# A change to a kernel

A Trainium2 kernel in Tile. Each change is traced through the code before it is run; then its result is given, and at the end why.

## The inputs

From the reference program:

~~~python
D_MODEL = 1024
BATCH = 1
SEQ = 512
DEPTH = 1
DEC_BATCH = 1
DEC_SEQ = 64
PAST_LEN = 128
CHUNK = 64
Q_BLOCK = 128
ROPE_THETA = 10000.0
NORM_EPS = 1e-6
NEG_INF = -1e30
MIX_WIDTH = D_MODEL
DIFF_HEADS = 4
DIFF_HEAD_DIM = 64
DIFF_WIDTH = DIFF_HEADS * 2 * DIFF_HEAD_DIM
MLA_HEADS = 4
MLA_Q_LORA = 256
MLA_KV_LORA = 128
MLA_NOPE = 128
MLA_ROPE = 64
MLA_V = 128
MLA_WIDTH = MLA_HEADS * MLA_V
MLA_SCALE = (MLA_NOPE + MLA_ROPE) ** -0.5
OFF_DQ = 0
OFF_DK = OFF_DQ + DIFF_WIDTH
OFF_DV = OFF_DK + DIFF_WIDTH
OFF_CQ = OFF_DV + DIFF_WIDTH
OFF_CKV = OFF_CQ + MLA_Q_LORA
OFF_KR = OFF_CKV + MLA_KV_LORA
IN_COLS = OFF_KR + MLA_ROPE
D_FF = 2816
CONV_W = 3
kernel_name = "hymba_diff_mla_convffn_stream_step"
_drawn_inputs = setup_inputs
def setup_inputs(seed: int = 0) -> dict:
    key = jax.random.key(seed)
    ks = jax.random.split(key, 32)
    f32 = jnp.float32
    def nrm(k, shape, scale=1.0):
        return jax.random.normal(k, shape, f32) * scale
    def gain(k, shape):
        return 1.0 + 0.05 * jax.random.normal(k, shape, f32)
    return {
        "x_prompt": nrm(ks[0], (BATCH, SEQ, D_MODEL)),
        "x_sample": nrm(ks[1], (DEC_BATCH, DEC_SEQ, D_MODEL)),
        "cache_diff_k": nrm(ks[2], (DEPTH, DEC_BATCH, PAST_LEN, DIFF_HEADS, 2, DIFF_HEAD_DIM)),
        "cache_diff_v": nrm(ks[3], (DEPTH, DEC_BATCH, PAST_LEN, DIFF_HEADS, 2 * DIFF_HEAD_DIM)),
        "cache_mla_ckv": nrm(ks[4], (DEPTH, DEC_BATCH, PAST_LEN, MLA_KV_LORA)),
        "cache_mla_krope": nrm(ks[5], (DEPTH, DEC_BATCH, PAST_LEN, MLA_ROPE)),
        "state_conv": nrm(ks[6], (DEPTH, DEC_BATCH, CONV_W - 1, D_FF)),
        "g_attn": gain(ks[7], (DEPTH, D_MODEL)),
        "w_in": nrm(ks[8], (DEPTH, D_MODEL, IN_COLS), D_MODEL ** -0.5),
        "lambda_q1": nrm(ks[9], (DEPTH, DIFF_HEAD_DIM), 0.1),
        "lambda_k1": nrm(ks[10], (DEPTH, DIFF_HEAD_DIM), 0.1),
        "lambda_q2": nrm(ks[11], (DEPTH, DIFF_HEAD_DIM), 0.1),
        "lambda_k2": nrm(ks[12], (DEPTH, DIFF_HEAD_DIM), 0.1),
        "g_diff_sub": gain(ks[13], (DEPTH, 2 * DIFF_HEAD_DIM)),
        "g_q_lora": gain(ks[14], (DEPTH, MLA_Q_LORA)),
        "w_q_b": nrm(ks[15], (DEPTH, MLA_Q_LORA, MLA_HEADS * (MLA_NOPE + MLA_ROPE)), MLA_Q_LORA ** -0.5),
        "g_kv_lora": gain(ks[16], (DEPTH, MLA_KV_LORA)),
        "w_kv_b": nrm(ks[17], (DEPTH, MLA_KV_LORA, MLA_HEADS * (MLA_NOPE + MLA_V)), MLA_KV_LORA ** -0.5),
        "w_out": nrm(ks[18], (DEPTH, MIX_WIDTH, D_MODEL), MIX_WIDTH ** -0.5),
        "g_ffn": gain(ks[19], (DEPTH, D_MODEL)),
        "w_up": nrm(ks[20], (DEPTH, D_MODEL, 2 * D_FF), D_MODEL ** -0.5),
        "w_conv": nrm(ks[21], (DEPTH, CONV_W, D_FF), CONV_W ** -0.5),
        "b_conv": nrm(ks[22], (DEPTH, D_FF), 0.01),
        "w_down": nrm(ks[23], (DEPTH, D_FF, D_MODEL), D_FF ** -0.5),
        "g_final": gain(ks[24], (D_MODEL,)),
    }
def setup_inputs(seed=0):
    import zlib
    import numpy as np
    out = dict(_drawn_inputs(seed))
    spreads = {}
    factors = {'lambda_q1': 18.539,
     'lambda_k1': 36.357,
     'g_q_lora': 8.0,
     'b_conv': 8.0,
     'lambda_q2': 8.0,
     'lambda_k2': 8.0}
    for name, (base, spread) in spreads.items():
        noise = np.random.default_rng([zlib.crc32(name.encode()), seed]).standard_normal(out[name].shape)
        drawn = base * np.exp(spread * noise) if base else spread * noise
        out[name] = __import__('jax').numpy.asarray(drawn.astype(out[name].dtype))
    for name, factor in factors.items():
        out[name] = (out[name] * factor).astype(out[name].dtype)
    return out
~~~

## The kernel

This version passes the check below.

~~~python
import math
from contextlib import ExitStack
import numpy as np
import concourse.bacc as bacc
import concourse.bass as bass
import concourse.tile as tile
from concourse import mybir
from concourse._compat import with_exitstack
from concourse.bass_utils import run_bass_kernel_spmd
F32 = mybir.dt.float32
F32R = mybir.dt.float32r
AF = mybir.ActivationFunctionType
ALU = mybir.AluOpType
AX = mybir.AxisListType
P = 128
D = 1024
KD = D // P
SEQ = 512
DEC = 64
PAST = 128
T = SEQ + DEC
TK = SEQ + PAST + DEC
HEADS = 4
DFF = 2816
NJ = DFF // P
CHUNK = 64
EPS = 1e-6
NEG = -1e30
LAM0 = 0.8 - 0.6 * math.exp(0.0)
MSCALE = 192.0 ** -0.5
DSCALE = 64.0 ** -0.5
GRP = ((0, 256), (256, 320))
SEGS = (4, 4, 4, 3, 3, 4)
V_GA, V_GF, V_GO = 0, 8, 16
V_GQ, V_GKV, V_GS = 24, 26, 27
V_CW, V_CB, V_ST = 28, 94, 116
V_LAM = 160
V_N = 160 + 256
@with_exitstack
def stream_step(ctx: ExitStack, tc: tile.TileContext, i, o):
    nc = tc.nc
    sb = ctx.enter_context(tc.tile_pool(name="sb", bufs=1))
    ps = ctx.enter_context(tc.tile_pool(name="ps", bufs=1, space=bass.MemoryType.PSUM))
    PS_BUFS = {"acc": 2, "S": 4, "T": 1, "O": 1}
    def psum(tag, name):
        return ps.tile([P, 512], F32, tag=tag, bufs=PS_BUFS[tag], name=name)
    def tmp(name, shape=(P, 580), tag="t", bufs=4, dt=F32):
        return sb.tile(list(shape), dt, tag=tag, bufs=bufs, name=name)
    def small(name, n, tag="sm"):
        return sb.tile([P, n], F32, tag=tag, bufs=16 if tag == "sm" else 8, name=name)
    def tt(out, a, b, op, eng=None):
        (eng or nc.vector).tensor_tensor(out=out, in0=a, in1=b, op=op)
    def stt(out, a, s, b, op0, op1):
        nc.vector.scalar_tensor_tensor(out=out, in0=a, scalar=s, in1=b, op0=op0, op1=op1)
    def split(hi, lo, src, eng=None):
        nc.scalar.copy(out=hi, in_=src)
        tt(lo, src, hi.bitcast(F32), ALU.subtract, eng)
    class Weights:
        def __init__(self, src, n, name):
            self.raw = sb.tile([P, 1024], F32, tag="wraw", bufs=3, name=name + "r")
            nc.sync.dma_start(out=self.raw[:, :n], in_=src)
            self.n = n
            self.name = name
            self.hi = self.lo = None
        def split(self, eng=None):
            n = self.n
            self.hi = sb.tile([P, 1024], F32R, tag="whi", bufs=4, name=self.name + "h")
            self.lo = sb.tile([P, 1024], F32R, tag="wlo", bufs=4, name=self.name + "l")
            split(self.hi[:, :n], self.lo[:, :n], self.raw[:, :n], eng)
            return self
    def mm3(out, w, wcols, x, xcols, k, first, last):
        wh, wl = w.hi[:, wcols], w.lo[:, wcols]
        xh, xl = x[0][k][:, xcols], x[1][k][:, xcols]
        nc.tensor.matmul(out, lhsT=wh, rhs=xh, start=first, stop=False)
        nc.tensor.matmul(out, lhsT=wh, rhs=xl, start=False, stop=False)
        nc.tensor.matmul(out, lhsT=wl, rhs=xh, start=False, stop=last)
    def gemm(out, w, woff, x, ks, xcols, m=P):
        for n, k in enumerate(ks):
            mm3(out, w, slice(woff + n * m, woff + (n + 1) * m), x, xcols, k,
                n == 0, n == len(ks) - 1)
    def quarters(name, dt=F32R):
        tiles = [sb.tile([P, 4, T], dt, tag="X", bufs=4, name=f"{name}{n}") for n in range(2)]
        return [tiles[k // 4][:, k % 4] for k in range(KD)], tiles
    vec = sb.tile([P, V_N], F32, tag="vec", name="vec")
    nc.sync.dma_start(out=vec, in_=i["vec"])
    ident = sb.tile([P, P], F32, tag="ident", name="ident")
    ones = sb.tile([P, P], F32, tag="ones", name="ones")
    mhalf = sb.tile([P, 1], F32, tag="mhalf", name="mhalf")
    nc.vector.memset(ones, 1.0)
    nc.vector.memset(mhalf, -0.5)
    def rsqrt_small(out, ms):
        tt(out, ms, mhalf[:ms.shape[0]].broadcast_to(list(ms.shape)), ALU.pow, nc.gpsimd)
    def norm_cols(sqs, cn, n, tag="acc", out=None):
        nt = (cn + P - 1) // P
        pc = psum(tag, "ncol")
        for t in range(nt):
            w = min(P, cn - t * P)
            for m, sq in enumerate(sqs):
                nc.tensor.matmul(pc[:w, t:t + 1], lhsT=sq[:, t * P:t * P + w], rhs=ones[:, 0:1],
                                 start=(m == 0), stop=(m == len(sqs) - 1))
        return norm_tail(pc, cn, n, out)
    def norm_tail(pc, cn, n, out=None):
        nt = (cn + P - 1) // P
        full = cn // P
        ms = small("ms", nt, "sn")
        if full < nt:
            nc.gpsimd.memset(ms[:, full:nt], 1.0)
            nc.vector.tensor_scalar(out=ms[:cn - full * P, full:nt], in0=pc[:cn - full * P, full:nt],
                                    scalar1=1.0 / n, scalar2=EPS, op0=ALU.mult, op1=ALU.add)
        nc.vector.tensor_scalar(out=ms[:, :full], in0=pc[:, :full], scalar1=1.0 / n, scalar2=EPS,
                                op0=ALU.mult, op1=ALU.add)
        rc = out if out is not None else small("rc", nt, "sn")
        rsqrt_small(rc[:, :nt], ms)
        return rc
    def spread(rc, c0, cn, tag="acc"):
        nt = (cn + P - 1) // P
        diag = tmp("diag", (P, 3, P), tag="ob", bufs=3)
        tt(diag[:, :nt, :], ident.unsqueeze(1).broadcast_to([P, nt, P]),
           rc[:, c0 // P:c0 // P + nt].unsqueeze(2).broadcast_to([P, nt, P]), ALU.mult)
        pb = psum(tag, "rbc")
        nc.tensor.matmul(pb[:, :cn], lhsT=ones, rhs=diag.rearrange("p a b -> p (a b)")[:, :cn],
                         start=True, stop=True)
        return pb
    warm = small("warm", 1)
    nc.scalar.activation(out=warm, in_=ones[:, 0:1], func=AF.Exp)
    (xh, xht), (xl, xlt) = quarters("xh"), quarters("xl")
    X = (xh, xl)
    xraw = sb.tile([P, KD, T], F32, tag="X3", name="xraw")
    w_k = []
    for k in range(KD):
        nc.sync.dma_start(out=xraw[:, k, :], in_=i["xT"][:, k, :])
        if k in (0, 3):
            w_k.append(Weights(i["w_in"][len(w_k)], 1024, f"wk{k}"))
    w_q = [Weights(i["w_in"][2], 1024, "wq0")]
    nc.sync.dma_start(out=ident, in_=i["ident"])
    sqt = sb.tile([P, KD, T], F32, tag="M", bufs=2, name="sqt")
    for k in range(KD):
        g = vec[:, V_GA + k:V_GA + k + 1]
        nc.scalar.activation(out=xh[k], in_=xraw[:, k, :], func=AF.Copy, scale=g)
        stt(xl[k], xraw[:, k, :], g, xh[k].bitcast(F32), ALU.mult, ALU.subtract)
        if k in (0, 3):
            w_k[k // 3].split()
        if k % 2 == 0:
            nc.scalar.activation(out=sqt[:, k, :], in_=xraw[:, k, :], func=AF.Square)
        else:
            tt(sqt[:, k, :], xraw[:, k, :], xraw[:, k, :], ALU.mult, nc.gpsimd)
            tt(sqt[:, k - 1, :], sqt[:, k - 1, :], sqt[:, k, :], ALU.add)
    cs = []
    for name in ("cos", "sin"):
        raw = tmp(name)
        nc.sync.dma_start(out=raw[:, :T], in_=i[name])
        cs.append(raw)
    w_q[0].split()
    w_q.append(Weights(i["w_in"][3], 1024, "wq1").split(nc.gpsimd))
    r_col = sb.tile([P, 5], F32, tag="rcol", name="r_col")
    norm_cols([sqt[:, k, :] for k in range(0, KD, 2)], T, D, "O", r_col)
    r_bc = sb.tile([P, T], F32, tag="r", name="r_bc")
    tabs = [tmp(name + "r", tag="rtab", bufs=2) for name in ("cos", "sin")]
    for c0, cn in GRP:
        pb = spread(r_col, c0, cn, "S")
        for n in range(2):
            tt(tabs[n][:, c0:c0 + cn], cs[n][:, c0:c0 + cn], pb[:, :cn], ALU.mult)
        nc.scalar.copy(out=r_bc[:, c0:c0 + cn], in_=pb[:, :cn])
    lv = vec[:, V_LAM:V_LAM + 256].rearrange("p (a b d) -> p a b d", a=2, b=2)
    lprod = tmp("lprod", (P, 2, 64), tag="rd", bufs=2)
    tt(lprod, lv[:, :, 0, :], lv[:, :, 1, :], ALU.mult)
    lsum = small("lsum", 2)
    nc.vector.tensor_reduce(out=lsum, in_=lprod, axis=AX.X, op=ALU.add)
    lexp = small("lexp", 2)
    nc.scalar.activation(out=lexp, in_=lsum, func=AF.Exp)
    nlam = sb.tile([P, 1], F32, tag="nlam", name="nlam")
    tt(nlam, lexp[:, 1:2], lexp[:, 0:1], ALU.subtract)
    nc.vector.tensor_scalar(out=nlam, in0=nlam, scalar1=-LAM0, scalar2=None, op0=ALU.add)
    gsub = sb.tile([P, 1], F32, tag="gsub", name="gsub")
    nc.vector.tensor_scalar(out=gsub, in0=vec[:, V_GS:V_GS + 1], scalar1=1.0 - LAM0, scalar2=None,
                            op0=ALU.mult)
    qkT = sb.tile([P, HEADS, T + TK], F32, tag="X3", name="qkT")
    qT = qkT[:, :, :T]
    kT = qkT[:, :, T:]
    vd = sb.tile([P, 6, 512], F32, tag="vd", name="vd")
    nc.sync.dma_start(out=kT[:, :, SEQ:SEQ + PAST], in_=i["c_dk"])
    nc.sync.dma_start(out=vd[:, 4, :], in_=i["c_dv"])
    def rope_evac(pa, c0, cn, ctab, stab, scale):
        out = []
        for tab in (ctab, stab):
            pr = tmp("pr", (P, 320), tag="rp", bufs=4)
            if scale is None:
                tt(pr[:, :cn], pa[:, :cn], tab[:, c0:c0 + cn], ALU.mult)
            else:
                stt(pr[:, :cn], pa[:, :cn], scale, tab[:, c0:c0 + cn], ALU.mult, ALU.mult)
            out.append(pr)
        return out
    def rope_pair(ws, x, ks, ctab, stab, stA, stB, scale, tags=("acc", "acc")):
        for g, (c0, cn) in enumerate(GRP):
            prods = []
            for n in range(2):
                acc = psum(tags[g], f"rp{n}")
                gemm(acc[:, :cn], ws[n], 0 if ws[0] is not ws[1] else n * len(ks) * P, x, ks,
                     slice(c0, c0 + cn))
                prods.append(rope_evac(acc, c0, cn, ctab, stab, scale))
            (ac, as_), (bc, bs) = prods
            tt(stA[:, c0:c0 + cn], ac[:, :cn], bs[:, :cn], ALU.subtract)
            tt(stB[:, c0:c0 + cn], bc[:, :cn], as_[:, :cn], ALU.add)
    def qk_pair(ws, pair, is_k, tags=("acc", "acc")):
        st = [tmp(f"st{n}") for n in range(2)]
        rope_pair(ws, X, range(KD), tabs[0], tabs[1], st[0], st[1], None if is_k else DSCALE, tags)
        for n in range(2):
            for hm in range(4):
                h, m = 2 * pair + hm // 2, hm % 2
                rows = slice(64 * m + 32 * n, 64 * m + 32 * n + 32)
                src = st[n][32 * hm:32 * hm + 32, :]
                if is_k:
                    nc.sync.dma_start(out=kT[rows, h, 0:SEQ], in_=src[:, 0:SEQ])
                    nc.sync.dma_start(out=kT[rows, h, SEQ + PAST:TK], in_=src[:, SEQ:T])
                else:
                    nc.sync.dma_start(out=qT[rows, h, :], in_=src[:, :T])
            if is_k:
                nc.sync.dma_start(out=o["kd"][2 * pair + n], in_=st[n][:, :T])
    def load_pair(idx):
        return [Weights(i["w_in"][idx + n], 1024, f"wi{idx + n}").split() for n in range(2)]
    qk_pair(w_k, 0, True, ("acc", "S"))
    qk_pair(w_q, 0, False, ("T", "acc"))
    lat = sb.tile([P, 2 * (2 * T + TK)], F32R, tag="M", bufs=2, name="lat")
    cq = lat[:, :4 * T].rearrange("p (s k t) -> p s k t", s=2, k=2)
    ckv = lat[:, 4 * T:].rearrange("p (s t) -> p s t", s=2)
    CQ = tuple([cq[:, n, k] for k in range(2)] for n in range(2))
    def latent(ws, n, gcol, outs, store):
        raws = []
        for w in ws:
            c = tmp("lc")
            for c0, cn in GRP:
                acc = psum("acc", "lacc")
                gemm(acc[:, :cn], w, 0, X, range(KD), slice(c0, c0 + cn))
                tt(c[:, c0:c0 + cn], acc[:, :cn], r_bc[:, c0:c0 + cn], ALU.mult)
            raws.append(c)
        for c0, cn in GRP:
            sqs = []
            for m, c in enumerate(raws):
                sq = tmp("lsq", (P, 320), tag="rp", bufs=4)
                nc.scalar.activation(out=sq[:, :cn], in_=c[:, c0:c0 + cn], func=AF.Square)
                sqs.append(sq)
            pb = spread(norm_cols(sqs, cn, n, "O"), 0, cn, "O")
            for m, c in enumerate(raws):
                stt(c[:, c0:c0 + cn], c[:, c0:c0 + cn], vec[:, gcol + m:gcol + m + 1], pb[:, :cn],
                    ALU.mult, ALU.mult)
        for m, c in enumerate(raws):
            for hi, lo, src in outs(m, c):
                split(hi, lo, src)
            if store is not None:
                nc.sync.dma_start(out=store, in_=c[:, :T])
    latent([Weights(i["w_in"][8 + n], 1024, f"wcq{n}").split() for n in range(2)], 256, V_GQ,
           lambda m, c: [(cq[:, 0, m, :], cq[:, 1, m, :], c[:, :T])], None)
    latent([Weights(i["w_in"][10], 1024, "wckv").split()], 128, V_GKV,
           lambda m, c: [(ckv[:, 0, 0:SEQ], ckv[:, 1, 0:SEQ], c[:, 0:SEQ]),
                         (ckv[:, 0, SEQ + PAST:TK], ckv[:, 1, SEQ + PAST:TK], c[:, SEQ:T])], o["ckv"])
    cc = tmp("cc", (P, P), tag="rd", bufs=2)
    nc.sync.dma_start(out=cc, in_=i["c_ckv"])
    split(ckv[:, 0, SEQ:SEQ + PAST], ckv[:, 1, SEQ:SEQ + PAST], cc)
    wv = [Weights(i["w_v"][n], 1024, f"wv{n}").split() for n in range(4)]
    xs = sb.tile([P, KD, P], F32R, tag="xs", name="xs")
    for n in range(2):
        nc.vector.tensor_copy(out=xs[:, 4 * n:4 * n + 4, 0:DEC], in_=xht[n][:, :, SEQ:T])
        nc.vector.tensor_copy(out=xs[:, 4 * n:4 * n + 4, DEC:P], in_=xlt[n][:, :, SEQ:T])
    for t in range(5):
        acc = psum("acc", "pv")
        for k in range(KD):
            wh = wv[k // 2].hi[:, (k % 2) * 512:(k % 2) * 512 + 512]
            wl = wv[k // 2].lo[:, (k % 2) * 512:(k % 2) * 512 + 512]
            a = xs[:, k, :] if t == 4 else xh[k][:, t * P:(t + 1) * P]
            nc.tensor.matmul(acc, lhsT=a, rhs=wh, start=(k == 0), stop=False)
            nc.tensor.matmul(acc, lhsT=a, rhs=wl, start=False, stop=(t == 4 and k == KD - 1))
            if t < 4:
                nc.tensor.matmul(acc, lhsT=xl[k][:, t * P:(t + 1) * P], rhs=wh, start=False,
                                 stop=(k == KD - 1))
        if t < 4:
            nc.scalar.activation(out=vd[:, t, :], in_=acc, func=AF.Copy, scale=r_col[:, t:t + 1])
        else:
            dst = vd[:DEC, 5, :]
            nc.scalar.copy(out=dst, in_=acc[DEC:P])
            tt(dst, dst, acc[:DEC], ALU.add)
            nc.scalar.activation(out=dst, in_=dst, func=AF.Copy, scale=r_col[:DEC, 4:5])
    nc.sync.dma_start(out=o["vp"], in_=vd[:, 0:4, :])
    nc.sync.dma_start(out=o["vs"], in_=vd[:DEC, 5, :])
    mixd = sb.tile([P, 2, HEADS, T], F32R, tag="M", bufs=2, name="mixd")
    def softmax(S, nk, masked, sums, name):
        m = sums.shape[1]
        Sv = S[:, :m * nk].rearrange("p (m k) -> p m k", m=m)
        if masked:
            nc.vector.memset(Sv[0:64, :, nk - 64:nk], NEG)
        nmax = small("nmax", 2)
        nc.vector.tensor_reduce(out=nmax[:, :m], in_=Sv, axis=AX.X, op=ALU.max, negate=True)
        ps_ = []
        for n in range(m):
            p = sb.tile([P, 512], F32, tag="P", bufs=4, name=name)
            nc.scalar.activation(out=p[:, :nk], in_=Sv[:, n], func=AF.Exp, bias=nmax[:, n:n + 1],
                                 accum_out=sums[:, n:n + 1])
            ps_.append(p)
        return ps_
    def transposed(a, nk, name):
        pt_ps = psum("T", "tp")
        pt = sb.tile([P, 512], F32, tag="PT", bufs=3, name=name)
        nb = (nk + P - 1) // P
        for n in range(nb):
            w = min(P, nk - n * P)
            nc.tensor.transpose(out=pt_ps[:w, n * P:n * P + P], in_=a[:, n * P:n * P + w],
                                identity=ident)
        full = nk // P * P
        nc.scalar.copy(out=pt[:, :full], in_=pt_ps[:, :full])
        if full < nk:
            nc.scalar.copy(out=pt[:nk - full, full:full + P], in_=pt_ps[:nk - full, full:full + P])
        return pt
    def diff_probs(score, nk, masked, sums):
        pr = []
        for m in range(2):
            S = psum("S", "S")
            score(S[:, :nk], m)
            pr += softmax(S, nk, masked, sums[:, m:m + 1], "p")
        p0, p1 = pr
        c1 = small("c1", 2)
        nc.vector.reciprocal(out=c1[:, 0:1], in_=sums[:, 1:2])
        stt(c1[:, 1:2], sums[:, 0:1], nlam, c1[:, 0:1], ALU.mult, ALU.mult)
        stt(p0[:, :nk], p1[:, :nk], c1[:, 1:2], p0[:, :nk], ALU.mult, ALU.add)
        return transposed(p0, nk, "aT")
    def diff_block(h, b, sums):
        nk = P * (b + 1)
        def score(S, m):
            nc.tensor.matmul(S, lhsT=qT[64 * m:64 * m + 64, h, b * P:(b + 1) * P],
                             rhs=kT[64 * m:64 * m + 64, h, 0:nk], start=True, stop=True)
        return diff_probs(score, nk, True, sums)
    def diff_sample(pair, sums):
        nk = PAST + DEC
        def score(S, m):
            for e in range(2):
                h = 2 * pair + e
                nc.tensor.matmul(S[64 * e:64 * e + 64], lhsT=qT[64 * m:64 * m + 64, h, SEQ:T],
                                 rhs=kT[64 * m:64 * m + 64, h, SEQ:TK], start=True, stop=True)
        return diff_probs(score, nk, False, sums)
    def av_block(O, ocols, v, h, b, pt):
        for n in range(b + 1):
            nc.tensor.matmul(O[:, ocols], lhsT=v[:, n, h * P:(h + 1) * P], rhs=pt[:, n * P:(n + 1) * P],
                             start=(n == 0), stop=(n == b))
    def av_sample(O, ocols, v, h, pt):
        e = h % 2
        nc.tensor.matmul(O[:, ocols], lhsT=v[:, 4, h * P:(h + 1) * P], rhs=pt[:, 64 * e:64 * e + 64],
                         start=True, stop=False)
        nc.tensor.matmul(O[:, ocols], lhsT=v[:DEC, 5, h * P:(h + 1) * P],
                         rhs=pt[:DEC, P + 64 * e:P + 64 * e + 64], start=False, stop=True)
    def diff_norm(O, n, sums, store):
        width = n * P
        ss = small("oss", n)
        for c in range(n):
            sq = tmp("osq", (P, P), tag="rd", bufs=2)
            nc.scalar.activation(out=sq, in_=O[:, c * P:(c + 1) * P], func=AF.Square,
                                 accum_out=ss[:, c:c + 1])
        ms = small("oms", n)
        s0 = sums[:, :, 0]
        stt(ms, s0, EPS, s0, ALU.mult, ALU.mult)
        stt(ms, ss, 1.0 / P, ms, ALU.mult, ALU.add)
        rn = small("orn", n)
        rsqrt_small(rn, ms)
        ob = sb.tile([P, 512], F32, tag="PT", bufs=3, name="ob")
        tt(ob[:, :width].rearrange("p (a b) -> p a b", b=P), O[:, :width].rearrange("p (a b) -> p a b", b=P),
           rn.unsqueeze(2).broadcast_to([P, n, P]), ALU.mult)
        ot = psum("T", "ot")
        for c in range(n):
            nc.tensor.transpose(out=ot[:, c * P:(c + 1) * P], in_=ob[:, c * P:(c + 1) * P], identity=ident)
        for hi, lo, cols in store:
            nc.scalar.activation(out=hi, in_=ot[:, cols], func=AF.Copy, scale=gsub)
            stt(lo, ot[:, cols], gsub, hi.bitcast(F32), ALU.mult, ALU.subtract)
    def av_tokens(O, orow, ocols, pts, n):
        for m, (lhsT, rhs) in enumerate(pts):
            nc.tensor.matmul(O[orow, ocols], lhsT=lhsT, rhs=rhs, start=(m == 0), stop=(m == n - 1))
    def diff_head(h):
        O = psum("O", "O")
        hc = slice(h * P, (h + 1) * P)
        sums = sb.tile([P, 4, 2], F32, tag="sums", bufs=3, name="sums")
        for b in range(4):
            pt = diff_block(h, b, sums[:, b])
            av_tokens(O, slice(0, P), slice(b * P, b * P + P),
                      [(pt[:, n * P:(n + 1) * P], vd[:, n, hc]) for n in range(b + 1)], b + 1)
        diff_norm(O, 4, sums, [(mixd[:, 0, h, 0:SEQ], mixd[:, 1, h, 0:SEQ], slice(0, SEQ))])
    def diff_pair(pair):
        diff_head(2 * pair)
        diff_head(2 * pair + 1)
        sums = sb.tile([P, 1, 2], F32, tag="sums", bufs=3, name="ssums")
        pt = diff_sample(pair, sums[:, 0])
        O = psum("O", "Os")
        for e in range(2):
            h = 2 * pair + e
            hc = slice(h * P, (h + 1) * P)
            av_tokens(O, slice(64 * e, 64 * e + 64), slice(0, P),
                      [(pt[:, 64 * e:64 * e + 64], vd[:, 4, hc]),
                       (pt[:DEC, P + 64 * e:P + 64 * e + 64], vd[:DEC, 5, hc])], 2)
        diff_norm(O, 1, sums, [(mixd[:, 0, 2 * pair + e, SEQ:T], mixd[:, 1, 2 * pair + e, SEQ:T],
                          slice(64 * e, 64 * e + 64)) for e in range(2)])
    diff_pair(0)
    qk_pair(load_pair(4), 1, True)
    qk_pair(load_pair(6), 1, False)
    wkr = Weights(i["w_kr"], 512, "wkr").split()
    krr = tmp("krr")
    for c0, cn in GRP:
        acc = psum("acc", "kracc")
        gemm(acc[:DEC, :cn], wkr, 0, X, range(KD), slice(c0, c0 + cn), m=DEC)
        nc.scalar.copy(out=krr[:DEC, c0:c0 + cn], in_=acc[:DEC, :cn])
    qn = sb.tile([P, HEADS, T], F32, tag="X", bufs=4, name="qn")
    qr = sb.tile([P, HEADS * T], F32R, tag="X", bufs=4, name="qr")
    qrp = qr[:, :HEADS * SEQ].rearrange("p (h t) -> p h t", h=HEADS)
    qrs = qr[:, HEADS * SEQ:]
    kr = sb.tile([P, 2, TK], F32R, tag="X", bufs=4, name="kr")
    knp = sb.tile([P, HEADS, SEQ], F32, tag="X", bufs=4, name="knp")
    kns = sb.tile([P, HEADS, PAST + DEC], F32, tag="kns", name="kns")
    krs = tmp("krs")
    nc.sync.dma_start(out=krs[0:32, :T], in_=krr[32:64, :T])
    nc.sync.dma_start(out=krs[32:64, :T], in_=krr[0:32, :T])
    ck, sk = tabs[0], tabs[1]
    kro = tmp("kro")
    tt(kro[:DEC, :T], krr[:DEC, :T], ck[:DEC, :T], ALU.mult)
    tt(krs[:DEC, :T], krs[:DEC, :T], sk[:DEC, :T], ALU.mult)
    tt(kro[0:32, :T], kro[0:32, :T], krs[0:32, :T], ALU.subtract)
    tt(kro[32:64, :T], kro[32:64, :T], krs[32:64, :T], ALU.add)
    nc.sync.dma_start(out=o["kr"], in_=kro[:DEC, :T])
    krd = tmp("krd", (P, TK), tag="krd", bufs=1)
    for e in range(2):
        rows = slice(64 * e, 64 * e + 64)
        nc.sync.dma_start(out=krd[rows, 0:SEQ], in_=kro[:DEC, 0:SEQ])
        nc.sync.dma_start(out=krd[rows, SEQ + PAST:TK], in_=kro[:DEC, SEQ:T])
        nc.sync.dma_start(out=krd[rows, SEQ:SEQ + PAST], in_=i["c_kr"])
    nc.scalar.copy(out=kr[:, 0, :], in_=krd)
    tt(kr[:DEC, 1, :], krd[:DEC], kr.bitcast(F32)[:DEC, 0, :], ALU.subtract)
    diff_pair(1)
    mtab = []
    for name in ("cos", "sin"):
        raw = tmp(name)
        nc.sync.dma_start(out=raw[:, :T], in_=i[name])
        mtab.append(raw)
    wr = Weights(i["w_qb"][:, 1024:], 512, "wqr").split()
    st = [tmp(f"qst{n}") for n in range(2)]
    rope_pair([wr, wr], CQ, range(2), mtab[0], mtab[1], st[0], st[1], MSCALE)
    for h in range(HEADS):
        qd = tmp("qd")
        for e in range(4):
            nc.sync.dma_start(out=qd[32 * e:32 * e + 32, :T], in_=st[e % 2][32 * h:32 * h + 32, :T])
        for dst, src in ((qrp[:, h, :], qd[:, :SEQ]), (qrs[:, h * DEC:(h + 1) * DEC], qd[:, SEQ:T])):
            nc.scalar.copy(out=dst, in_=src)
            tt(dst[DEC:P], src[DEC:P], dst.bitcast(F32)[DEC:P], ALU.subtract)
    wn = Weights(i["w_qb"][:, 0:1024], 1024, "wqn").split()
    for h in range(HEADS):
        for c0, cn in GRP:
            acc = psum("acc", "qnacc")
            gemm(acc[:, :cn], wn, h * 256, CQ, range(2), slice(c0, c0 + cn))
            nc.scalar.activation(out=qn[:, h, c0:c0 + cn], in_=acc[:, :cn], func=AF.Copy, scale=MSCALE)
    wkv = Weights(i["w_kvb"], 1024, "wkv").split()
    CK = ([ckv[:, 0]], [ckv[:, 1]])
    for h in range(HEADS):
        for c0, cn, dst in ((0, 256, knp), (256, 256, knp), (SEQ, PAST + DEC, kns)):
            acc = psum("acc", "knacc")
            gemm(acc[:, :cn], wkv, h * P, CK, range(1), slice(c0, c0 + cn))
            nc.scalar.copy(out=dst[:, h, c0 % SEQ:c0 % SEQ + cn], in_=acc[:, :cn])
    vm = sb.tile([P, 6, 512], F32, tag="vd", name="vm")
    for t in range(6):
        m = P if t < 5 else DEC
        a, b = ckv[:, 0, t * P:t * P + m], ckv[:, 1, t * P:t * P + m]
        acc = psum("acc", "vmacc")
        nc.tensor.matmul(acc[:m], lhsT=a, rhs=wkv.hi[:, 512:], start=True, stop=False)
        nc.tensor.matmul(acc[:m], lhsT=a, rhs=wkv.lo[:, 512:], start=False, stop=False)
        nc.tensor.matmul(acc[:m], lhsT=b, rhs=wkv.hi[:, 512:], start=False, stop=True)
        nc.scalar.copy(out=vm[:m, t, :], in_=acc[:m])
    SCALE_ENG = nc.vector
    mixm = sb.tile([P, 2, HEADS, T], F32R, tag="M", bufs=2, name="mixm")
    def mla_scores(S, h, b):
        nk = P * (b + 1)
        q = slice(b * P, b * P + P)
        nc.tensor.matmul(S[:, :nk], lhsT=qn[:, h, q], rhs=knp[:, h, :nk], start=True, stop=False)
        nc.tensor.matmul(S[:, :nk], lhsT=qrp[:, h, q], rhs=kr[:, 0, :nk], start=False, stop=False)
        nc.tensor.matmul(S[:, :nk], lhsT=qrp[:DEC, h, q], rhs=kr[:DEC, 1, :nk], start=False, stop=True)
    def mla_sample_scores(S, h):
        nk = PAST + DEC
        nc.tensor.matmul(S[:, :nk], lhsT=qrs[:, h * DEC:h * DEC + P], rhs=kr[:, 0, SEQ:TK], start=True, stop=False)
        nc.tensor.matmul(S[:, :nk], lhsT=qrs[:DEC, h * DEC:h * DEC + P], rhs=kr[:DEC, 1, SEQ:TK],
                         start=False, stop=False)
        for e in range(2):
            nc.tensor.matmul(S[64 * e:64 * e + 64, :nk], lhsT=qn[:, h + e, SEQ:T], rhs=kns[:, h + e, :],
                             start=False, stop=True)
    def mla_probs(S, nk, b):
        sums = small("msum", 1)
        p, = softmax(S, nk, b is not None, sums, "p")
        rs = small("mrs", 1)
        nc.vector.reciprocal(out=rs, in_=sums)
        SCALE_ENG.tensor_scalar(out=p[:, :nk], in0=p[:, :nk], scalar1=rs, scalar2=1.0, op0=ALU.mult,
                                op1=ALU.mult)
        return transposed(p, nk, "pT")
    def mla_group(grp):
        c0, cn = GRP[grp]
        sampleT = None
        for h in range(HEADS):
            O = psum("O", "Om")
            for n, b in enumerate((2 * grp, 2 * grp + 1)):
                nk = P * (b + 1)
                S = psum("S", "Sm")
                mla_scores(S, h, b)
                av_block(O, slice(n * P, n * P + P), vm, h, b, mla_probs(S, nk, b))
            if grp == 1:
                if h % 2 == 0:
                    S = psum("S", "Sms")
                    mla_sample_scores(S, h)
                    sampleT = mla_probs(S, PAST + DEC, None)
                av_sample(O, slice(256, 320), vm, h, sampleT)
            ob = tmp("omb", (P, 320), tag="ob", bufs=3)
            nc.scalar.copy(out=ob[:, :cn], in_=O[:, :cn])
            split(mixm[:, 0, h, c0:c0 + cn], mixm[:, 1, h, c0:c0 + cn], ob[:, :cn])
    mla_group(0)
    mla_group(1)
    x1 = sb.tile([P, KD, T], F32, tag="X3", name="x1")
    nc.sync.dma_start(out=x1, in_=i["xT"])
    H2 = (quarters("h2h")[0], quarters("h2l")[0])
    def out_gemm(w, half, seg, x, ks, grp, f, tag="acc"):
        c0, cn = GRP[grp]
        acc = psum(tag, "yacc")
        gemm(acc[:, :cn], w, half, x, ks, slice(c0, c0 + cn))
        dst = x1[:, f, c0:c0 + cn]
        tt(dst, dst, acc[:, :cn], ALU.add)
    class Norm:
        def __init__(self, grp, name):
            self.c0, self.cn = GRP[grp]
            self.acc = tmp(name, (P, 320), tag="rtab", bufs=2)
            self.n = 0
        def add(self, f):
            src = x1[:, f, self.c0:self.c0 + self.cn]
            acc = self.acc[:, :self.cn]
            if self.n == 0:
                nc.scalar.activation(out=acc, in_=src, func=AF.Square)
            else:
                sq = tmp("nsq", (P, 320), tag="rd", bufs=2)
                nc.scalar.activation(out=sq[:, :self.cn], in_=src, func=AF.Square)
                tt(acc, acc, sq[:, :self.cn], ALU.add, nc.vector if f == 7 else nc.gpsimd)
            self.n += 1
        def finish(self):
            return spread(norm_cols([self.acc], self.cn, D, "O"), 0, self.cn, "O")
    MD = tuple([mixd[:, n, k] for k in range(HEADS)] for n in range(2))
    MM = tuple([mixm[:, n, k] for k in range(HEADS)] for n in range(2))
    for fp in range(4):
        w = Weights(i["w_out"][0, fp], 1024, f"wo{fp}").split()
        for e in range(2):
            for grp in range(2):
                out_gemm(w, e * 512, 0, MD, range(4), grp, 2 * fp + e)
    wo = [Weights(i["w_out"][1, fp], 1024, f"wp{fp}").split() for fp in range(4)]
    for grp in range(2):
        c0, cn = GRP[grp]
        nrm = Norm(grp, f"n2{grp}")
        for f in range(8):
            out_gemm(wo[f // 2], (f % 2) * 512, 1, MM, range(4), grp, f, ("acc", "S")[grp])
            nrm.add(f)
        rn = nrm.finish()
        for k in range(KD):
            t = tmp("h2t", (P, 320), tag="rp", bufs=4)
            stt(t[:, :cn], x1[:, k, c0:c0 + cn], vec[:, V_GF + k:V_GF + k + 1], rn[:, :cn],
                ALU.mult, ALU.mult)
            split(H2[0][k][:, c0:c0 + cn], H2[1][k][:, c0:c0 + cn], t[:, :cn])
    cst = sb.tile([P, NJ, 4], F32, tag="cst", name="cst")
    zero = sb.tile([P, 2], F32, tag="zero", name="zero")
    nc.vector.memset(zero, 0.0)
    UP_TAGS = ("acc", "S")
    def up(j, act, slot):
        wg = Weights(i["w_up"][NJ + j], 1024, f"wg{j}").split()
        wu = Weights(i["w_up"][j], 1024, f"wu{j}").split()
        G = tmp("G", tag="rtab", bufs=2)
        nc.gpsimd.tensor_copy(out=G[:, 0:2], in_=zero)
        nc.gpsimd.tensor_copy(out=G[:, 514:516], in_=vec[:, V_ST + 2 * j:V_ST + 2 * j + 2])
        us = []
        for n, (c0, cn) in enumerate(GRP):
            acc = psum(("acc", "S")[n], "gacc")
            gemm(acc[:, :cn], wg, 0, H2, range(KD), slice(c0, c0 + cn))
            if n == 0:
                nc.scalar.copy(out=G[:, 2:258], in_=acc[:, :256])
            else:
                nc.scalar.copy(out=G[:, 258:514], in_=acc[:, :256])
                nc.scalar.copy(out=G[:, 516:580], in_=acc[:, 256:320])
        for n, (c0, cn) in enumerate(GRP):
            acc = psum(("acc", "S")[n], "uacc")
            gemm(acc[:, :cn], wu, 0, H2, range(KD), slice(c0, c0 + cn))
            us.append(acc)
        nc.gpsimd.tensor_copy(out=cst[:, j, 0:2], in_=G[:, 512:514])
        nc.gpsimd.tensor_copy(out=cst[:, j, 2:4], in_=G[:, 578:580])
        cw = [vec[:, V_CW + 3 * j + n:V_CW + 3 * j + n + 1] for n in range(3)]
        cb = vec[:, V_CB + j:V_CB + j + 1]
        c = tmp("conv", tag="t", bufs=4)
        nc.vector.tensor_scalar(out=c[:, :578], in0=G[:, 0:578], scalar1=cw[0], scalar2=cb,
                                op0=ALU.mult, op1=ALU.add)
        stt(c[:, :578], G[:, 1:579], cw[1], c[:, :578], ALU.mult, ALU.add)
        stt(c[:, :578], G[:, 2:580], cw[2], c[:, :578], ALU.mult, ALU.add)
        a = tmp("silu", tag="t", bufs=4)
        nc.scalar.activation(out=a[:, :578], in_=c[:, :578], func=AF.Silu)
        tt(c[:, 0:256], a[:, 0:256], us[0][:, :256], ALU.mult)
        tt(c[:, 256:512], a[:, 256:512], us[1][:, :256], ALU.mult)
        tt(c[:, 512:576], a[:, 514:578], us[1][:, 256:320], ALU.mult)
        split(act[:, 0, slot, :], act[:, 1, slot, :], c[:, :T])
    def down_w(s, base, fp):
        n = SEGS[s]
        return Weights(i[f"w_dn{s}"][fp], 2 * n * P, f"wd{s}{fp}").split()
    def down(s, act, last):
        n = SEGS[s]
        A = tuple([act[:, m, k] for k in range(n)] for m in range(2))
        if not last:
            for fp in range(4):
                w = down_w(s, 0, fp)
                for e in range(2):
                    for grp in range(2):
                        out_gemm(w, e * n * P, 2, A, range(n), grp, 2 * fp + e, tag=("T", "O")[grp])
            return
        ws = [down_w(s, 0, fp) for fp in range(4)]
        for grp in range(2):
            c0, cn = GRP[grp]
            nrm = Norm(grp, f"nf{grp}")
            for f in range(8):
                out_gemm(ws[f // 2], (f % 2) * n * P, 2, A, range(n), grp, f, tag=("acc", "S")[grp])
                nrm.add(f)
            rn = nrm.finish()
            for f in range(8):
                y = x1[:, f, c0:c0 + cn]
                stt(y, y, vec[:, V_GO + f:V_GO + f + 1], rn[:, :cn], ALU.mult, ALU.mult)
                nc.sync.dma_start(out=o["y"][f, :, c0:c0 + cn], in_=y)
    acts = []
    j = 0
    for s, n in enumerate(SEGS):
        act = sb.tile([P, 2, n, T], F32R, tag="M", bufs=2, name=f"act{s}")
        acts.append(act)
        for slot in range(n):
            up(j, act, slot)
            j += 1
        if s > 0:
            down(s - 1, acts[s - 1], False)
    nc.sync.dma_start(out=o["conv"], in_=cst)
    down(len(SEGS) - 1, acts[-1], True)
def _tables():
    inv = (np.float32(10000.0) ** (-np.arange(32, dtype=np.float32) * np.float32(2.0 / 64))).astype(np.float32)
    pos = np.concatenate([np.arange(SEQ), PAST + np.arange(DEC)]).astype(np.float32)
    ang = (pos[:, None] * inv[None, :]).astype(np.float32).astype(np.float64)
    cos = np.tile(np.cos(ang).T, (4, 1))
    sin = np.tile(np.sin(ang).T, (4, 1))
    f = lambda a: np.ascontiguousarray(a.astype(np.float32))
    return f(cos), f(sin)
def _ktiles(w):
    k, n = w.shape
    return np.ascontiguousarray(w.reshape(k // P, P, n).transpose(1, 0, 2)).reshape(P, -1)
def _layout(a):
    a = {k: np.asarray(v) for k, v in a.items()}
    d = {}
    x = np.concatenate([a["x_prompt"][0], a["x_sample"][0]], 0)
    d["xT"] = np.ascontiguousarray(x.T.reshape(KD, P, T).transpose(1, 0, 2))
    w_in = a["w_in"][0]
    tiles = []
    for pair in range(2):
        for off in (512, 0):
            for half in range(2):
                cols = np.concatenate([off + (4 * pair + hm) * 64 + 32 * half + np.arange(32)
                                       for hm in range(4)])
                tiles.append(w_in[:, cols])
    tiles += [w_in[:, 1536:1664], w_in[:, 1664:1792], w_in[:, 1792:1920]]
    d["w_in"] = np.stack([_ktiles(t) for t in tiles])
    d["w_kr"] = _ktiles(w_in[:, 1920:1984])
    wv = _ktiles(w_in[:, 1024:1536]).reshape(P, 4, 1024)
    d["w_v"] = np.ascontiguousarray(wv.transpose(1, 0, 2))
    wq = a["w_q_b"][0].reshape(256, 4, 192)
    nope = [_ktiles(wq[:, h, :128]) for h in range(4)]
    rope = [_ktiles(wq[:, :, 128 + 32 * n:160 + 32 * n].reshape(256, 128)) for n in range(2)]
    d["w_qb"] = np.ascontiguousarray(np.concatenate(nope + rope, 1))
    wk = a["w_kv_b"][0].reshape(128, 4, 256)
    d["w_kvb"] = np.ascontiguousarray(np.concatenate([wk[:, :, :128].reshape(128, 512),
                                                      wk[:, :, 128:].reshape(128, 512)], 1))
    wo = a["w_out"][0].reshape(2, 4, P, 4, 2, P)
    d["w_out"] = np.ascontiguousarray(wo.transpose(0, 3, 2, 4, 1, 5)).reshape(2, 4, P, 1024)
    wu = a["w_up"][0].reshape(KD, P, 2 * NJ, P)
    d["w_up"] = np.ascontiguousarray(wu.transpose(2, 1, 0, 3)).reshape(2 * NJ, P, 1024)
    wd = a["w_down"][0].reshape(NJ, P, 4, 2, P)
    j = 0
    for s, n in enumerate(SEGS):
        d[f"w_dn{s}"] = np.ascontiguousarray(wd[j:j + n].transpose(2, 1, 3, 0, 4)).reshape(4, P, 2 * n * P)
        j += n
    d["c_dk"] = np.ascontiguousarray(a["cache_diff_k"][0, 0].transpose(2, 3, 1, 0)).reshape(P, 4, PAST)
    d["c_dv"] = np.ascontiguousarray(a["cache_diff_v"][0, 0]).reshape(PAST, 512)
    d["c_ckv"] = np.ascontiguousarray(a["cache_mla_ckv"][0, 0].T)
    d["c_kr"] = np.ascontiguousarray(a["cache_mla_krope"][0, 0].T)
    fm = lambda v: v.reshape(-1, P).T
    lam = np.concatenate([a["lambda_q1"][0], a["lambda_k1"][0], a["lambda_q2"][0], a["lambda_k2"][0]])
    d["vec"] = np.ascontiguousarray(np.concatenate([
        fm(a["g_attn"][0]), fm(a["g_ffn"][0]), fm(a["g_final"]), fm(a["g_q_lora"][0]),
        fm(a["g_kv_lora"][0]), fm(a["g_diff_sub"][0]),
        a["w_conv"][0].reshape(3, NJ, P).transpose(2, 1, 0).reshape(P, -1),
        fm(a["b_conv"][0]),
        a["state_conv"][0, 0].reshape(2, NJ, P).transpose(2, 1, 0).reshape(P, -1),
        np.tile(lam[None], (P, 1))], 1))
    d["cos"], d["sin"] = _tables()
    d["ident"] = np.eye(P, dtype=np.float32)
    return d
_OUTS = {"kd": (4, P, T), "vp": (P, 4, 512), "vs": (DEC, 512), "ckv": (P, T), "kr": (DEC, T),
         "conv": (P, NJ, 4), "y": (KD, P, T)}
def kernel(**inputs):
    arrays = {"in_" + k: v for k, v in _layout(inputs).items()}
    nc = bacc.Bacc("TRN2", target_bir_lowering=False, num_devices=1)
    ins = {k[3:]: nc.dram_tensor(k, v.shape, mybir.dt.from_np(v.dtype), kind="ExternalInput").ap()
           for k, v in arrays.items()}
    outs = {k: nc.dram_tensor("out_" + k, s, F32, kind="ExternalOutput").ap() for k, s in _OUTS.items()}
    with tile.TileContext(nc) as tc:
        stream_step(tc, ins, outs)
    r = run_bass_kernel_spmd(nc, [arrays], core_ids=[0])
    g = {k: np.asarray(r.results[0]["out_" + k]) for k in _OUTS}
    y = g["y"].reshape(D, T).T
    kd = g["kd"].reshape(2, 2, 4, 32, T).transpose(4, 0, 2, 1, 3).reshape(T, 4, 2, 64)
    vp = g["vp"].transpose(1, 0, 2).reshape(SEQ, 4, 128)
    vs = g["vs"].reshape(DEC, 4, 128)
    ckv = g["ckv"].T
    kr = g["kr"].T
    conv = g["conv"].transpose(2, 1, 0).reshape(4, DFF)
    c = np.ascontiguousarray
    return (c(y[None, :SEQ]), c(y[None, SEQ:]),
            c(kd[None, None, :SEQ]), c(vp[None, None]), c(ckv[None, None, :SEQ]), c(kr[None, None, :SEQ]),
            c(conv[None, None, :2]),
            c(kd[None, None, SEQ:]), c(vs[None, None]), c(ckv[None, None, SEQ:]), c(kr[None, None, SEQ:]),
            c(conv[None, None, 2:]))
~~~

## The check

Each version is built for the chip and then run in the instruction-level simulator with its race detector on. The run must end, and the outputs must be finite and agree with the reference within bounds. A version can fail by a data race, a semaphore race, a deadlock, NaN or inf, wrong values, a read of memory that it has not written, or a refusal by the build. The simulator fills memory that was never written with NaN and refuses most reads of bytes that still belong to an earlier tile. Tile gives a tile its slot at its first write; tiles of one tag take their slots in the order in which the code first writes them, while other ready work may be reordered; a deadlock over slots is found when the kernel is built.

## Change 1, to the kernel above

~~~diff
--- before.py
+++ after.py
@@ -21,6 +21,8 @@
 T = SEQ + DEC
 TK = SEQ + PAST + DEC
 HEADS = 4
+RATIO1 = 1.3
+RATIO2 = 1.0
 DFF = 2816
 NJ = DFF // P
 CHUNK = 64
@@ -201,9 +203,31 @@
             (ac, as_), (bc, bs) = prods
             tt(stA[:, c0:c0 + cn], ac[:, :cn], bs[:, :cn], ALU.subtract)
             tt(stB[:, c0:c0 + cn], bc[:, :cn], as_[:, :cn], ALU.add)
+            yield 6 * len(ks) * cn
+    def run(g):
+        for _ in g:
+            pass
+    def merge(a, b, ratio):
+        ca = cb = 0.0
+        live = [True, True]
+        while any(live):
+            pick = 0 if live[0] and (not live[1] or ca * ratio <= cb) else 1
+            try:
+                c = next((a, b)[pick])
+                if pick == 0:
+                    ca += c
+                else:
+                    cb += c
+            except StopIteration:
+                live[pick] = False
+    def chain(*gs):
+        for g in gs:
+            yield from g
     def qk_pair(ws, pair, is_k, tags=("acc", "acc")):
         st = [tmp(f"st{n}") for n in range(2)]
-        rope_pair(ws, X, range(KD), tabs[0], tabs[1], st[0], st[1], None if is_k else DSCALE, tags)
+        if callable(ws):
+            ws = ws()
+        yield from rope_pair(ws, X, range(KD), tabs[0], tabs[1], st[0], st[1], None if is_k else DSCALE, tags)
         for n in range(2):
             for hm in range(4):
                 h, m = 2 * pair + hm // 2, hm % 2
@@ -218,8 +242,8 @@
                 nc.sync.dma_start(out=o["kd"][2 * pair + n], in_=st[n][:, :T])
     def load_pair(idx):
         return [Weights(i["w_in"][idx + n], 1024, f"wi{idx + n}").split() for n in range(2)]
-    qk_pair(w_k, 0, True, ("acc", "S"))
-    qk_pair(w_q, 0, False, ("T", "acc"))
+    run(qk_pair(w_k, 0, True, ("acc", "S")))
+    run(qk_pair(w_q, 0, False, ("T", "acc")))
     lat = sb.tile([P, 2 * (2 * T + TK)], F32R, tag="M", bufs=2, name="lat")
     cq = lat[:, :4 * T].rearrange("p (s k t) -> p s k t", s=2, k=2)
     ckv = lat[:, 4 * T:].rearrange("p (s t) -> p s t", s=2)
@@ -378,10 +402,11 @@
             pt = diff_block(h, b, sums[:, b])
             av_tokens(O, slice(0, P), slice(b * P, b * P + P),
                       [(pt[:, n * P:(n + 1) * P], vd[:, n, hc]) for n in range(b + 1)], b + 1)
+            yield (b + 1) * P * 14
         diff_norm(O, 4, sums, [(mixd[:, 0, h, 0:SEQ], mixd[:, 1, h, 0:SEQ], slice(0, SEQ))])
     def diff_pair(pair):
-        diff_head(2 * pair)
-        diff_head(2 * pair + 1)
+        yield from diff_head(2 * pair)
+        yield from diff_head(2 * pair + 1)
         sums = sb.tile([P, 1, 2], F32, tag="sums", bufs=3, name="ssums")
         pt = diff_sample(pair, sums[:, 0])
         O = psum("O", "Os")
@@ -393,15 +418,7 @@
                        (pt[:DEC, P + 64 * e:P + 64 * e + 64], vd[:DEC, 5, hc])], 2)
         diff_norm(O, 1, sums, [(mixd[:, 0, 2 * pair + e, SEQ:T], mixd[:, 1, 2 * pair + e, SEQ:T],
                           slice(64 * e, 64 * e + 64)) for e in range(2)])
-    diff_pair(0)
-    qk_pair(load_pair(4), 1, True)
-    qk_pair(load_pair(6), 1, False)
-    wkr = Weights(i["w_kr"], 512, "wkr").split()
-    krr = tmp("krr")
-    for c0, cn in GRP:
-        acc = psum("acc", "kracc")
-        gemm(acc[:DEC, :cn], wkr, 0, X, range(KD), slice(c0, c0 + cn), m=DEC)
-        nc.scalar.copy(out=krr[:DEC, c0:c0 + cn], in_=acc[:DEC, :cn])
+        yield 2 * P * 14
     qn = sb.tile([P, HEADS, T], F32, tag="X", bufs=4, name="qn")
     qr = sb.tile([P, HEADS * T], F32R, tag="X", bufs=4, name="qr")
     qrp = qr[:, :HEADS * SEQ].rearrange("p (h t) -> p h t", h=HEADS)
@@ -409,53 +426,68 @@
     kr = sb.tile([P, 2, TK], F32R, tag="X", bufs=4, name="kr")
     knp = sb.tile([P, HEADS, SEQ], F32, tag="X", bufs=4, name="knp")
     kns = sb.tile([P, HEADS, PAST + DEC], F32, tag="kns", name="kns")
-    krs = tmp("krs")
-    nc.sync.dma_start(out=krs[0:32, :T], in_=krr[32:64, :T])
-    nc.sync.dma_start(out=krs[32:64, :T], in_=krr[0:32, :T])
-    ck, sk = tabs[0], tabs[1]
-    kro = tmp("kro")
-    tt(kro[:DEC, :T], krr[:DEC, :T], ck[:DEC, :T], ALU.mult)
-    tt(krs[:DEC, :T], krs[:DEC, :T], sk[:DEC, :T], ALU.mult)
-    tt(kro[0:32, :T], kro[0:32, :T], krs[0:32, :T], ALU.subtract)
-    tt(kro[32:64, :T], kro[32:64, :T], krs[32:64, :T], ALU.add)
-    nc.sync.dma_start(out=o["kr"], in_=kro[:DEC, :T])
-    krd = tmp("krd", (P, TK), tag="krd", bufs=1)
-    for e in range(2):
-        rows = slice(64 * e, 64 * e + 64)
-        nc.sync.dma_start(out=krd[rows, 0:SEQ], in_=kro[:DEC, 0:SEQ])
-        nc.sync.dma_start(out=krd[rows, SEQ + PAST:TK], in_=kro[:DEC, SEQ:T])
-        nc.sync.dma_start(out=krd[rows, SEQ:SEQ + PAST], in_=i["c_kr"])
-    nc.scalar.copy(out=kr[:, 0, :], in_=krd)
-    tt(kr[:DEC, 1, :], krd[:DEC], kr.bitcast(F32)[:DEC, 0, :], ALU.subtract)
-    diff_pair(1)
-    mtab = []
-    for name in ("cos", "sin"):
-        raw = tmp(name)
-        nc.sync.dma_start(out=raw[:, :T], in_=i[name])
-        mtab.append(raw)
-    wr = Weights(i["w_qb"][:, 1024:], 512, "wqr").split()
-    st = [tmp(f"qst{n}") for n in range(2)]
-    rope_pair([wr, wr], CQ, range(2), mtab[0], mtab[1], st[0], st[1], MSCALE)
-    for h in range(HEADS):
-        qd = tmp("qd")
-        for e in range(4):
-            nc.sync.dma_start(out=qd[32 * e:32 * e + 32, :T], in_=st[e % 2][32 * h:32 * h + 32, :T])
-        for dst, src in ((qrp[:, h, :], qd[:, :SEQ]), (qrs[:, h * DEC:(h + 1) * DEC], qd[:, SEQ:T])):
-            nc.scalar.copy(out=dst, in_=src)
-            tt(dst[DEC:P], src[DEC:P], dst.bitcast(F32)[DEC:P], ALU.subtract)
-    wn = Weights(i["w_qb"][:, 0:1024], 1024, "wqn").split()
-    for h in range(HEADS):
+    lw = {}
+    def shared_key():
+        wkr = Weights(i["w_kr"], 512, "wkr").split()
+        krr = tmp("krr")
         for c0, cn in GRP:
-            acc = psum("acc", "qnacc")
-            gemm(acc[:, :cn], wn, h * 256, CQ, range(2), slice(c0, c0 + cn))
-            nc.scalar.activation(out=qn[:, h, c0:c0 + cn], in_=acc[:, :cn], func=AF.Copy, scale=MSCALE)
-    wkv = Weights(i["w_kvb"], 1024, "wkv").split()
-    CK = ([ckv[:, 0]], [ckv[:, 1]])
-    for h in range(HEADS):
-        for c0, cn, dst in ((0, 256, knp), (256, 256, knp), (SEQ, PAST + DEC, kns)):
-            acc = psum("acc", "knacc")
-            gemm(acc[:, :cn], wkv, h * P, CK, range(1), slice(c0, c0 + cn))
-            nc.scalar.copy(out=dst[:, h, c0 % SEQ:c0 % SEQ + cn], in_=acc[:, :cn])
+            acc = psum("acc", "kracc")
+            gemm(acc[:DEC, :cn], wkr, 0, X, range(KD), slice(c0, c0 + cn), m=DEC)
+            nc.scalar.copy(out=krr[:DEC, c0:c0 + cn], in_=acc[:DEC, :cn])
+            yield 24 * cn
+        krs = tmp("krs")
+        nc.sync.dma_start(out=krs[0:32, :T], in_=krr[32:64, :T])
+        nc.sync.dma_start(out=krs[32:64, :T], in_=krr[0:32, :T])
+        ck, sk = tabs[0], tabs[1]
+        kro = tmp("kro")
+        tt(kro[:DEC, :T], krr[:DEC, :T], ck[:DEC, :T], ALU.mult)
+        tt(krs[:DEC, :T], krs[:DEC, :T], sk[:DEC, :T], ALU.mult)
+        tt(kro[0:32, :T], kro[0:32, :T], krs[0:32, :T], ALU.subtract)
+        tt(kro[32:64, :T], kro[32:64, :T], krs[32:64, :T], ALU.add)
+        nc.sync.dma_start(out=o["kr"], in_=kro[:DEC, :T])
+        krd = tmp("krd", (P, TK), tag="krd", bufs=1)
+        for e in range(2):
+            rows = slice(64 * e, 64 * e + 64)
+            nc.sync.dma_start(out=krd[rows, 0:SEQ], in_=kro[:DEC, 0:SEQ])
+            nc.sync.dma_start(out=krd[rows, SEQ + PAST:TK], in_=kro[:DEC, SEQ:T])
+            nc.sync.dma_start(out=krd[rows, SEQ:SEQ + PAST], in_=i["c_kr"])
+        nc.scalar.copy(out=kr[:, 0, :], in_=krd)
+        tt(kr[:DEC, 1, :], krd[:DEC], kr.bitcast(F32)[:DEC, 0, :], ALU.subtract)
+    def latent_up():
+        mtab = []
+        for name in ("cos", "sin"):
+            raw = tmp(name)
+            nc.sync.dma_start(out=raw[:, :T], in_=i[name])
+            mtab.append(raw)
+        wr = Weights(i["w_qb"][:, 1024:], 512, "wqr").split()
+        st = [tmp(f"qst{n}") for n in range(2)]
+        yield from rope_pair([wr, wr], CQ, range(2), mtab[0], mtab[1], st[0], st[1], MSCALE)
+        for h in range(HEADS):
+            qd = tmp("qd")
+            for e in range(4):
+                nc.sync.dma_start(out=qd[32 * e:32 * e + 32, :T], in_=st[e % 2][32 * h:32 * h + 32, :T])
+            for dst, src in ((qrp[:, h, :], qd[:, :SEQ]), (qrs[:, h * DEC:(h + 1) * DEC], qd[:, SEQ:T])):
+                nc.scalar.copy(out=dst, in_=src)
+                tt(dst[DEC:P], src[DEC:P], dst.bitcast(F32)[DEC:P], ALU.subtract)
+        wn = Weights(i["w_qb"][:, 0:1024], 1024, "wqn").split()
+        for h in range(HEADS):
+            for c0, cn in GRP:
+                acc = psum("acc", "qnacc")
+                gemm(acc[:, :cn], wn, h * 256, CQ, range(2), slice(c0, c0 + cn))
+                nc.scalar.activation(out=qn[:, h, c0:c0 + cn], in_=acc[:, :cn], func=AF.Copy, scale=MSCALE)
+                yield 6 * cn
+        lw["wkv"] = wkv = Weights(i["w_kvb"], 1024, "wkv").split()
+        CK = ([ckv[:, 0]], [ckv[:, 1]])
+        for h in range(HEADS):
+            for c0, cn, dst in ((0, 256, knp), (256, 256, knp), (SEQ, PAST + DEC, kns)):
+                acc = psum("acc", "knacc")
+                gemm(acc[:, :cn], wkv, h * P, CK, range(1), slice(c0, c0 + cn))
+                nc.scalar.copy(out=dst[:, h, c0 % SEQ:c0 % SEQ + cn], in_=acc[:, :cn])
+                yield 3 * cn
+    merge(chain(diff_pair(0), diff_pair(1)),
+          chain(qk_pair(lambda: load_pair(4), 1, True), qk_pair(lambda: load_pair(6), 1, False),
+                shared_key(), latent_up()), RATIO1)
+    wkv = lw["wkv"]
     vm = sb.tile([P, 6, 512], F32, tag="vd", name="vm")
     for t in range(6):
         m = P if t < 5 else DEC
@@ -499,6 +531,7 @@
                 S = psum("S", "Sm")
                 mla_scores(S, h, b)
                 av_block(O, slice(n * P, n * P + P), vm, h, b, mla_probs(S, nk, b))
+                yield nk * 12
             if grp == 1:
                 if h % 2 == 0:
                     S = psum("S", "Sms")
@@ -508,8 +541,6 @@
             ob = tmp("omb", (P, 320), tag="ob", bufs=3)
             nc.scalar.copy(out=ob[:, :cn], in_=O[:, :cn])
             split(mixm[:, 0, h, c0:c0 + cn], mixm[:, 1, h, c0:c0 + cn], ob[:, :cn])
-    mla_group(0)
-    mla_group(1)
     x1 = sb.tile([P, KD, T], F32, tag="X3", name="x1")
     nc.sync.dma_start(out=x1, in_=i["xT"])
     H2 = (quarters("h2h")[0], quarters("h2l")[0])
@@ -538,11 +569,14 @@
             return spread(norm_cols([self.acc], self.cn, D, "O"), 0, self.cn, "O")
     MD = tuple([mixd[:, n, k] for k in range(HEADS)] for n in range(2))
     MM = tuple([mixm[:, n, k] for k in range(HEADS)] for n in range(2))
-    for fp in range(4):
-        w = Weights(i["w_out"][0, fp], 1024, f"wo{fp}").split()
-        for e in range(2):
-            for grp in range(2):
-                out_gemm(w, e * 512, 0, MD, range(4), grp, 2 * fp + e)
+    def out_diff():
+        for fp in range(4):
+            w = Weights(i["w_out"][0, fp], 1024, f"wo{fp}").split()
+            for e in range(2):
+                for grp in range(2):
+                    out_gemm(w, e * 512, 0, MD, range(4), grp, 2 * fp + e)
+                    yield 12 * GRP[grp][1]
+    merge(chain(mla_group(0), mla_group(1)), out_diff(), RATIO2)
     wo = [Weights(i["w_out"][1, fp], 1024, f"wp{fp}").split() for fp in range(4)]
     for grp in range(2):
         c0, cn = GRP[grp]
~~~

### Trace

1. The diff, hunk by hunk.
   - Constants: `RATIO1 = 1.3`, `RATIO2 = 1.0`.
   - `rope_pair` gains `yield 6 * len(ks) * cn` per group. `run`, `merge` and `chain` are new. `qk_pair` accepts a callable `ws` and becomes a generator.
   - The first two `qk_pair` calls are wrapped in `run`.
   - `diff_head` yields after each block. `diff_pair` uses `yield from` and yields once at its end. The straight-line calls and the wkr block go away.
   - `shared_key` and `latent_up` hold the old code for krr, krs, kro, krd, kr, qn, qr and knp. `lw` carries `wkv`. A `merge` interleaves the two diff pairs with the projections. It touches PSUM tags S, T, O and acc, and SBUF tags t, rp, X, X3, whi, wlo and wraw.
   - `mla_group` yields per block, and its calls move below the tile() calls of x1 and H2.
   - `out_diff` is a generator merged with the mla groups.

2. Are all generators consumed? `rope_pair` has two callers, `qk_pair` and `latent_up`, and both use `yield from`. `diff_head` is used only in `diff_pair`, with `yield from`. `run` drains the two early `qk_pair` calls. `w_k` and `w_q` are lists, so `callable(ws)` is false for them, and the lambdas give `load_pair` later. `lw["wkv"]` is set before `merge` returns, since `merge` loops until both sides have stopped. No body is dropped.

3. PSUM in merge 1. The diff side takes S (4), T (1) and O (1); the projection side takes acc (2) by the default tags. O stays open over the yields of `diff_head`, but no projection code asks for O. Each yield follows a finished `stop=True` group. The Trainium skill's PSUM page says that a first matmul clears the written-bits over its whole bank and the quadrants written, so an interleaving inside one bank would matter. The two sides share no tag, so no bank is shared. That closes it.

4. SBUF tags in merge 1. Tag t: st, krr, krs, kro, mtab, qst and qd are all first written on the projection side, in the old order. Tags rp, whi, wlo and wraw also belong to that side only. P, PT, sm, sums and rd belong to the diff side. Tag X: `kr` is written first, in `shared_key`, after its gemm, which is the last reader of `X`. Tag M: `mixd` takes the place of `sqt`, and `lat` stays live until vm. No slot cycle appears.

5. Data between the sides. Which shared tiles does one side write and the other read? `qkT` is one. `diff_block` reads `qT[64 * m:64 * m + 64, h, b * P:(b + 1) * P]` and `kT[..., h, 0:nk]`. For h = 2 and 3 these bytes are written by the DMAs of `qk_pair(..., 1, ...)`, on the projection side. Previously both calls stood before `diff_pair(1)`. Now only the cost comparison places them.

6. Costs. Diff side per head: (b+1)·128·14 = 1792, 3584, 5376, 7168, sum 17920. The pair's last yield is 3584, so pair 0 totals 39424. Projection side, per `qk_pair`: 48·256 = 12288, then 48·320 = 15360, sum 27648. Two calls give 55296.

7. `merge` by hand; side a is picked if ca·1.3 <= cb.
   - 0 <= 0: a, ca = 1792. 2329.6 > 0: b, cb = 12288.
   - a, 5376 (6988.8 fits): a, 10752. 13977.6 > 12288: b, 27648.
   - a, 17920; 23296 fits: a, 19712; 25625.6 fits: a, 23296. 30284.8 > 27648: b, 39936. This resume first issues the kT DMAs of pair 1, then loads `load_pair(6)` and runs group 0 of q.
   - 30284.8 fits: a, 28672; 37273.6 fits: a, 35840. 46592 > 39936: b, 55296.
   - 46592 fits: a runs the norm of head 1 and the sample of pair 0, ca = 39424.
   - 51251.2 <= 55296: a again. This enters `diff_head(2)`, block 0.

8. Where is side b then? Its cb of 55296 came from the second yield inside `rope_pair`. The loop `nc.sync.dma_start(out=qT[rows, h, :], in_=src[:, :T])` stands after the `yield from` of `qk_pair`, so it is emitted only on the next resume. Therefore `qT[:, 2, 0:128]` has no write in the traced program when the matmul with `lhsT=qT[0:64, 2, 0:128]` is emitted. After that block ca = 41216, 53580.8 still fits, and block 1 reads `qT[:, 2, 128:256]` too. Then 44800·1.3 = 58240 > 55296 returns to b, which writes qT for heads 2 and 3.

9. Does anything else write those bytes earlier? The first `qk_pair` on `w_q` has pair = 0, so h = 0 or 1. The cache DMA writes only kT columns SEQ to SEQ+PAST. `qkT` has tag X3 with one slot, which held `xraw` before. The bytes of heads 2 in the qT part are thus still those of `xraw` or unwritten for `qkT`. Tile derives dependencies from traced order, so the later DMA becomes a write after the read, and no wait makes the read see it. It is ordered the wrong way, not unordered, so this is not a race.

10. kT for head 2: written when b resumed towards 39936, before block 0 of head 2. That operand is sound; the fault is qT alone.

11. Merge 2, briefly. `x1` takes X3 after every qkT reader, and `mixd` is complete. Out_diff uses acc while mla uses S, T and O. H2 gets its slots at first write, after the mla groups. `mixm` waits for `lat`, whose last readers are the vm matmuls above it. Nothing fails there.

12. Weighing. The order in step 7 is fixed arithmetic at build time, so the early read occurs on every schedule, with no slot cycle to stop the build first. The forecast is that the simulator refuses the read of `qT` head 2, whose bytes `qkT` has not written and which belonged to `xraw`.

Verdict before the run: it reads memory that it has not written, or goes out of bounds (chance of passing: 3 in 100).

### Result

The version read memory that it had not written, or went out of bounds.

~~~text
RuntimeError: Attempt to read data for sbuf tensor qkT_196 (id: 43) accessed memory that's potentially conflicting with
  - xraw_74 (line 130, id: 15)
~~~

## Trying a fix

Steps 8 and 9 found it: the read of qkT_196 (id: 43) is `diff_head(2)` using unwritten `qT`, whose bytes were xraw_74's (line 130, id: 15). A repair must finish both pair-1 `qk_pair` calls before `diff_pair(1)`; splitting the merge there guarantees it whatever the costs.

~~~diff
--- before.py
+++ after.py
@@ -485,7 +485,7 @@
                 nc.scalar.copy(out=dst[:, h, c0 % SEQ:c0 % SEQ + cn], in_=acc[:, :cn])
                 yield 3 * cn
-    merge(chain(diff_pair(0), diff_pair(1)),
-          chain(qk_pair(lambda: load_pair(4), 1, True), qk_pair(lambda: load_pair(6), 1, False),
-                shared_key(), latent_up()), RATIO1)
+    merge(diff_pair(0),
+          chain(qk_pair(lambda: load_pair(4), 1, True), qk_pair(lambda: load_pair(6), 1, False)), RATIO1)
+    merge(diff_pair(1), chain(shared_key(), latent_up()), RATIO1)
     wkv = lw["wkv"]
     vm = sb.tile([P, 6, 512], F32, tag="vd", name="vm")
~~~

The first `merge` ends only when both generators stop, so every `qT` and `kT` DMA of pair 1 precedes `diff_pair(1)`. Each tag keeps its order of first writes and no buffer is added. `shared_key` still holds the last read of `X` before `kr` takes a slot. The remaining risk is a slot cycle or a fault in the second interleaving that the early read hid; none shows in the code. Chance of passing: 90 in 100.

The patched version passed the check.

The pass confirms that draining both pair-1 `qk_pair` generators before `diff_pair(1)` removes the early read; the patched version was not run on a chip. The patch cures the fault. It gives up one cost count over all phases: `shared_key` and `latent_up` can no longer interleave with `diff_pair(0)`, which by step 7 had ended before them anyway. The "must" in the try is too strict: the rule asks only that the copies of a head precede the first score matmul that reads that head.

## Why change 1 failed

The rule, that a tile's bytes must be written before the traced read, comes from the check's text and the message. Before the change plain program order kept it: both pair-1 `qk_pair` calls, copies included, stood whole before `diff_pair(1)`.

A chip would be harmed too: by the code, the program computes scores from leftover bytes and writes q afterwards. Not run.

The trace in hindsight. Steps 7 and 8 decided it and hold when recounted, the return to the projections at 58240 included. The message names `xraw`, as step 12 forecast. The pass of the patched version supports steps 3, 4 and 11: it keeps the same generators and tags and the second merge.

To carry over. When straight-line phases become generators merged by cost, list the tiles that one side writes and the other reads, and run the cost counter to the first read of each part that is written separately, here each head of `qkT`. Remember that code after a yield is emitted only on the next resume.
